# A change to a kernel

A Trainium2 kernel in raw Bass for eight cores. Each change is traced through the code before it is run; then its result is given, and at the end why.

## The reference

~~~python
import jax, jax.numpy as jnp
from jax import lax
import numpy as np
D_MODEL = 2048
BATCH = 8
SEQ = 2048
DEPTH = 4
CHUNK = 64
QBLK = 128
EPS = 1e-6
A_HEADS = 8
A_NOPE = 128
A_ROPE = 64
A_VDIM = 128
A_QLORA = 512
A_KVLORA = 256
ROPE_THETA = 10000.0
B_HEADS = 8
B_HDIM = 128
B_PREV = 8
B_BAND = (B_PREV + 1) * CHUNK
REL_CLIP = 128
SG_WIDTH = D_MODEL
SG_GROUPS = 8
SG_LEN = 128
A_WIDTH = A_HEADS * A_VDIM
B_WIDTH = B_HEADS * B_HDIM
AB_WIDTH = A_WIDTH + B_WIDTH
AB_IN = A_QLORA + A_KVLORA + A_ROPE + 3 * B_WIDTH + AB_WIDTH
N_EVEN = (DEPTH + 1) // 2
N_ODD = DEPTH // 2
kernel_name = "hybrid_mla_bandattn_gmlp_sandwich_adaln"
def rmsnorm(x, g):
    xf = x.astype(jnp.float32)
    y = xf * lax.rsqrt(jnp.mean(xf * xf, axis=-1, keepdims=True) + EPS)
    return y.astype(x.dtype) * g
def layernorm(x, g, b):
    xf = x.astype(jnp.float32)
    mu = jnp.mean(xf, axis=-1, keepdims=True)
    var = jnp.mean(jnp.square(xf - mu), axis=-1, keepdims=True)
    return ((xf - mu) * lax.rsqrt(var + EPS)).astype(x.dtype) * g + b
def rope(x, pos):
    half = x.shape[-1] // 2
    freqs = ROPE_THETA ** (-jnp.arange(half, dtype=jnp.float32) / half)
    ang = pos[:, None] * freqs[None, :]
    cos = jnp.cos(ang)[:, None, :].astype(x.dtype)
    sin = jnp.sin(ang)[:, None, :].astype(x.dtype)
    x1, x2 = x[..., :half], x[..., half:]
    return jnp.concatenate([x1 * cos - x2 * sin, x1 * sin + x2 * cos], axis=-1)
def chunk_causal_attention(q, k, v):
    bsz, s_len, h, dk = q.shape
    nb = s_len // QBLK
    scale = dk ** -0.5
    qb = q.reshape(bsz, nb, QBLK, h, dk).swapaxes(0, 1)
    kchunk = jnp.arange(s_len) // CHUNK
    def one(args):
        qi, i = args
        s = jnp.einsum('bqhd,bkhd->bhqk', qi, k, preferred_element_type=jnp.float32) * scale
        qchunk = (i * QBLK + jnp.arange(QBLK)) // CHUNK
        mask = kchunk[None, :] <= qchunk[:, None]
        p = jax.nn.softmax(jnp.where(mask, s, -jnp.inf), axis=-1)
        return jnp.einsum('bhqk,bkhd->bqhd', p.astype(v.dtype), v)
    o = lax.map(one, (qb, jnp.arange(nb)))
    return o.swapaxes(0, 1).reshape(bsz, s_len, h, v.shape[-1])
def chunk_band_attention(q, k, v, rel_table):
    bsz, s_len, h, d = q.shape
    nc = s_len // CHUNK
    scale = d ** -0.5
    pad = ((0, 0), (B_PREV * CHUNK, 0), (0, 0), (0, 0))
    kp = jnp.pad(k, pad)
    vp = jnp.pad(v, pad)
    rel = (B_PREV * CHUNK + jnp.arange(CHUNK))[:, None] - jnp.arange(B_BAND)[None, :]
    bias = rel_table[:, jnp.clip(rel, -REL_CLIP, REL_CLIP) + REL_CLIP].astype(jnp.float32)
    def one(i):
        qi = lax.dynamic_slice_in_dim(q, i * CHUNK, CHUNK, axis=1)
        kb = lax.dynamic_slice_in_dim(kp, i * CHUNK, B_BAND, axis=1)
        vb = lax.dynamic_slice_in_dim(vp, i * CHUNK, B_BAND, axis=1)
        s = jnp.einsum('bqhd,bkhd->bhqk', qi, kb, preferred_element_type=jnp.float32) * scale + bias[None]
        valid = (i - B_PREV) * CHUNK + jnp.arange(B_BAND) >= 0
        p = jax.nn.softmax(jnp.where(valid[None, None, None, :], s, -jnp.inf), axis=-1)
        return jnp.einsum('bhqk,bkhd->bqhd', p.astype(vb.dtype), vb)
    o = lax.map(one, jnp.arange(nc))
    return o.swapaxes(0, 1).reshape(bsz, s_len, h, d)
def mla_band_mixer(h, w_in, g_q, w_uq, g_kv, w_ukv, rel_table, w_out, pos):
    bsz, s_len, _ = h.shape
    z = h @ w_in
    o1 = A_QLORA
    o2 = o1 + A_KVLORA
    o3 = o2 + A_ROPE
    o4 = o3 + B_WIDTH
    o5 = o4 + B_WIDTH
    o6 = o5 + B_WIDTH
    cq, ckv, kr, bq, bk, bv, gate = jnp.split(z, [o1, o2, o3, o4, o5, o6], axis=-1)
    q = (rmsnorm(cq, g_q) @ w_uq).reshape(bsz, s_len, A_HEADS, A_NOPE + A_ROPE)
    q = jnp.concatenate([q[..., :A_NOPE], rope(q[..., A_NOPE:], pos)], axis=-1)
    kv = (rmsnorm(ckv, g_kv) @ w_ukv).reshape(bsz, s_len, A_HEADS, A_NOPE + A_VDIM)
    kr = rope(kr[:, :, None, :], pos)
    k = jnp.concatenate([kv[..., :A_NOPE], jnp.broadcast_to(kr, (bsz, s_len, A_HEADS, A_ROPE))], axis=-1)
    oa = chunk_causal_attention(q, k, kv[..., A_NOPE:]).reshape(bsz, s_len, A_WIDTH)
    shp = (bsz, s_len, B_HEADS, B_HDIM)
    ob = chunk_band_attention(bq.reshape(shp), bk.reshape(shp), bv.reshape(shp), rel_table)
    ob = ob.reshape(bsz, s_len, B_WIDTH)
    y = jnp.concatenate([oa, ob], axis=-1) * jax.nn.silu(gate)
    return y @ w_out
def spatial_gating_mixer(h, w_in, ln_g, ln_b, w_s, b_s, w_out):
    bsz, s_len, _ = h.shape
    u, v, gate = jnp.split(h @ w_in, 3, axis=-1)
    v = layernorm(v, ln_g, ln_b)
    n = s_len // SG_LEN
    dg = SG_WIDTH // SG_GROUPS
    v = v.reshape(bsz, n, SG_LEN, SG_GROUPS, dg)
    cpos = jnp.arange(SG_LEN) // CHUNK
    mask = cpos[None, :] <= cpos[:, None]
    ws = jnp.where(mask[None], w_s, jnp.zeros((), w_s.dtype))
    sv = jnp.einsum('gij,bnjgd->bnigd', ws, v) + b_s.T[:, :, None]
    y = u * sv.reshape(bsz, s_len, SG_WIDTH) * jax.nn.silu(gate)
    return y @ w_out
def setup_inputs(seed: int = 0) -> dict:
    key = jax.random.key(seed)
    ks = jax.random.split(key, 20)
    f32 = jnp.float32
    nrm = lambda k, shp, s: jax.random.normal(k, shp, f32) * s
    return {
        "x": nrm(ks[0], (BATCH, SEQ, D_MODEL), 1.0),
        "c": nrm(ks[1], (BATCH, D_MODEL), 1.0),
        "w_mod": nrm(ks[2], (DEPTH, D_MODEL, 3 * D_MODEL), 0.5 * D_MODEL ** -0.5),
        "b_mod": nrm(ks[3], (DEPTH, 3 * D_MODEL), 0.01),
        "g_pre": 1.0 + nrm(ks[4], (DEPTH, D_MODEL), 0.05),
        "g_post": 1.0 + nrm(ks[5], (DEPTH, D_MODEL), 0.05),
        "ab_w_in": nrm(ks[6], (N_EVEN, D_MODEL, AB_IN), D_MODEL ** -0.5),
        "a_g_q": 1.0 + nrm(ks[7], (N_EVEN, A_QLORA), 0.05),
        "a_w_uq": nrm(ks[8], (N_EVEN, A_QLORA, A_HEADS * (A_NOPE + A_ROPE)), A_QLORA ** -0.5),
        "a_g_kv": 1.0 + nrm(ks[9], (N_EVEN, A_KVLORA), 0.05),
        "a_w_ukv": nrm(ks[10], (N_EVEN, A_KVLORA, A_HEADS * (A_NOPE + A_VDIM)), A_KVLORA ** -0.5),
        "b_rel_bias": nrm(ks[11], (N_EVEN, B_HEADS, 2 * REL_CLIP + 1), 0.5),
        "ab_w_out": nrm(ks[12], (N_EVEN, AB_WIDTH, D_MODEL), AB_WIDTH ** -0.5),
        "sg_w_in": nrm(ks[13], (N_ODD, D_MODEL, 3 * SG_WIDTH), D_MODEL ** -0.5),
        "sg_ln_g": 1.0 + nrm(ks[14], (N_ODD, SG_WIDTH), 0.05),
        "sg_ln_b": nrm(ks[15], (N_ODD, SG_WIDTH), 0.01),
        "sg_w_s": nrm(ks[16], (N_ODD, SG_GROUPS, SG_LEN, SG_LEN), 0.5 * SG_LEN ** -0.5),
        "sg_b_s": 1.0 + nrm(ks[17], (N_ODD, SG_GROUPS, SG_LEN), 0.05),
        "sg_w_out": nrm(ks[18], (N_ODD, SG_WIDTH, D_MODEL), SG_WIDTH ** -0.5),
    }
def reference(x, c, w_mod, b_mod, g_pre, g_post, ab_w_in, a_g_q, a_w_uq, a_g_kv, a_w_ukv,
              b_rel_bias, ab_w_out, sg_w_in, sg_ln_g, sg_ln_b, sg_w_s, sg_b_s, sg_w_out):
    pos = jnp.arange(x.shape[1], dtype=jnp.float32)
    cs = jax.nn.silu(c)
    for l in range(DEPTH):
        mod = cs @ w_mod[l] + b_mod[l]
        shift, scale, gate = jnp.split(mod[:, None, :], 3, axis=-1)
        h = rmsnorm(x, g_pre[l]) * (1 + scale) + shift
        i = l // 2
        if l % 2 == 0:
            y = mla_band_mixer(h, ab_w_in[i], a_g_q[i], a_w_uq[i], a_g_kv[i], a_w_ukv[i],
                               b_rel_bias[i], ab_w_out[i], pos)
        else:
            y = spatial_gating_mixer(h, sg_w_in[i], sg_ln_g[i], sg_ln_b[i], sg_w_s[i],
                                     sg_b_s[i], sg_w_out[i])
        x = x + gate * rmsnorm(y, g_post[l])
    return x
~~~

## The kernel

This version passes the check below. Parts that the changes do not touch are left out, as marked.

~~~python
import numpy as np
from contextlib import ExitStack
import concourse.bass as bass
import concourse.mybir as mybir
from concourse.bass_utils import run_bass_kernel_spmd
F32 = mybir.dt.float32
BF16 = mybir.dt.bfloat16
AF = mybir.ActivationFunctionType
ALU = mybir.AluOpType
S = 2048
D = 2048
DEPTH = 4
# ... lines 13 to 34 left out
class Prog:
    NS = 16
    def __init__(self, nc, es):
        self.nc = nc
        self.sem = {e: es.enter_context(nc.semaphore("s_" + e)) for e in CE}
# ... lines 40 to 48 left out
        self.pend = {e: ([], [], []) for e in CE}
# ... lines 50 to 74 left out
    def op(self, eng, fn, r=(), w=(), wp=(), sig=True, dma=False):
# ... lines 76 to 79 left out
        wp = [u for t in wp for u in (t, *t.al)]
        mine = ()
        if eng != "pe":
            xs = [t for t in (*r, *w, *wp) if t.psum]
# ... lines 84 to 96 left out
        else:
            xs = ()
# ... lines 99 to 174 left out
def build(depth=DEPTH):
# ... lines 176 to 178 left out
        return nc.dram_tensor(name, list(shape), dt, kind="ExternalInput").ap()
    def dscr(name, shape, dt):
        return nc.dram_tensor(name, list(shape), dt).ap()
    x_in = din("x", [S, D])
# ... lines 183 to 206 left out
    XS = [dscr("XA", [S, D], F32), dscr("XB", [S, D], F32)]
# ... lines 208 to 210 left out
    with es:
        def sb(name, shape, dt):
            return es.enter_context(nc.sbuf_tensor(name, list(shape), dt))
        RG = [sb("RG0", [128, 32800], BF16), sb("RG1", [128, 32800], BF16)]
        G = [RG[r][:, 0:32768].rearrange("p (k t) -> p k t", t=2048) for r in range(2)]
        W = sb("W", [128, 16384], BF16)
        R = sb("R", [128, 11 * 2048 + 32], BF16)
# ... lines 218 to 220 left out
        st = sb("st", [128, 64], F32)
# ... lines 222 to 233 left out
        V_t = [cut_toks(516 * i, 516 * (i + 1)) for i in range(8)]
        GX_t = [Tok("GX%d" % i) for i in range(2)]
        PS_t = [Tok("PS%d" % i, psum=True) for i in range(8)]
# ... lines 237 to 241 left out
        X_t = {id(XS[0]): [Tok("XA%d" % i) for i in range(16)], id(XS[1]): [Tok("XB%d" % i) for i in range(16)],
# ... lines 243 to 245 left out
        def gt(r, ks, ts_):
            return [GT[r][k][t] for k in ks for t in ts_]
        T16 = range(16)
        def Rb(a, n):
            x = 32 if a >= 24 else 0
            assert a >= 24 or a + n <= 24
            return R[:, a * 512 + x:(a + n) * 512 + x]
        def Rf(a, n):
            return Rb(a, n).bitcast(F32)
        def RT(a, n):
            ks = []
            for k in range(a, a + n):
                if 16 <= k < 24:
                    ks += cut_toks(512 * (k - 16), 512 * (k - 15))
                else:
                    ks.append(Rt[k])
            return list(dict.fromkeys(ks))
# ... lines 263 to 268 left out
        def bank(b):
            return PS[:, b * 512:(b + 1) * 512]
# ... lines 271 to 275 left out
        def act(o, i, func, r, w=(), wp=(), bias=None, scale=None, accum=None):
            kw = {}
            if bias is not None:
                kw["bias"] = bias
            if scale is not None:
                kw["scale"] = scale
            if accum is not None:
                kw["accum_out"] = accum
            P.op("act", lambda e: e.activation(out=o, in_=i, func=func, **kw), r=r, w=w, wp=wp)
        def ts(eng, o, i, s1, s2, op0, op1, r, w=(), wp=()):
# ... lines 286 to 289 left out
        def stt(eng, o, i0, sc, i1, op0, op1, r, w=(), wp=()):
            P.op(eng, lambda e: e.scalar_tensor_tensor(o, i0, sc, i1, op0, op1), r=r, w=w, wp=wp)
        def tt(eng, o, i0, i1, op, r, w=(), wp=()):
            P.op(eng, lambda e: e.tensor_tensor(o, i0, i1, op), r=r, w=w, wp=wp)
        def cp(eng, o, i, r, w=(), wp=()):
            P.op(eng, lambda e: e.tensor_copy(o, i), r=r, w=w, wp=wp)
        def recip(o, i, r, w=(), wp=()):
            P.op("dve", lambda e: e.reciprocal(o, i), r=r, w=w, wp=wp)
        def mset(eng, o, val, w=(), wp=()):
            P.op(eng, lambda e: e.memset(o, val), w=w, wp=wp)
        def dma(q, o, i, r=(), w=(), wp=()):
            P.op(q, lambda e: e.dma_start(out=o, in_=i), r=r, w=w, wp=wp, dma=True)
# ... lines 302 to 308 left out
        def newst():
            si = rr["st"] % 8
            rr["st"] += 1
            return si * 8, [st_t[si]]
        def tile(t):
            return slice(t * 128, (t + 1) * 128)
        def rstd_of(c, s_, n, k=0):
            act(st[:, c + k + 1:c + k + 2], st[:, c + k:c + k + 1], AF.Sqrt, r=s_, w=s_, bias=EPS, scale=1.0 / n)
            recip(st[:, c + k + 2:c + k + 3], st[:, c + k + 1:c + k + 2], r=s_, w=s_)
            return st[:, c + k + 2:c + k + 3]
        def wload(view, src, toks):
            dma("pool", view, src.rearrange("(k p) c -> p k c", p=128), w=toks)
        def strip_rows(v):
            return v.rearrange("(j c) -> j c", c=512).unsqueeze(1).to_broadcast([4, 32, 512])
        class Mods:
            def __init__(self, thirds, nkc, bufs, hl, hlt, rt, rtt, lag):
                self.lag, self.clock, self.at = lag, 0, []
                self.hl, self.hlt = hl, hlt
                self.loads = [(th, j, kc) for th in thirds for j in range(4) for kc in range(0, 16, nkc)]
                self.nkc, self.bufs, self.rt, self.rtt = nkc, bufs, rt, rtt
                self.nl = 0
                self.nop = 0
                self.pend = None
                self.row = None
                self.total = len(self.loads) * nkc
            def left(self):
                return self.total - self.nop + (1 if self.pend or self.row else 0)
            def load(self):
                if self.nl < len(self.loads) and self.nl < self.nop // self.nkc + len(self.bufs):
                    (l, k), j, kc = self.loads[self.nl]
                    buf, toks = self.bufs[self.nl % len(self.bufs)]
                    c0 = k * 2048 + j * 512
                    wload(buf.rearrange("p (k c) -> p k c", c=512), w_mod[l, kc * 128:(kc + self.nkc) * 128, c0:c0 + 512], toks)
# ... lines 342 to 348 stand in the diff
                n = self.nop // self.nkc
                (l, k), j, kc = self.loads[n]
                q = self.nop % self.nkc
                kc += q
                buf, toks = self.bufs[n % len(self.bufs)]
                if j == 0 and kc == 8:
                    dma("sp", self.rt, strip_rows(b_mod[l, k * 2048:(k + 1) * 2048]), w=self.rtt)
                w = buf[:, q * 512:(q + 1) * 512]
                sc = ccol_t[:, kc:kc + 1]
                if kc == 0:
                    ts("dve", acc[:], w, sc, None, ALU.mult, None, r=toks + [c_t], w=[acc_t])
                else:
                    stt("dve", acc[:], w, sc, acc[:], ALU.mult, ALU.add, r=toks + [c_t, acc_t], w=[acc_t])
                self.nop += 1
                if kc == 15:
                    self.pend = ((l, k), j)
                    self.ready = False
                return True
            def prep(self):
                if self.pend is None or self.ready:
                    return False
                self.ready = True
                hi, lo = self.hl[:, 0:512], self.hl[:, 512:1024]
                cp("dve", hi, acc[:], r=[acc_t], w=self.hlt)
                tt("dve", lo, acc[:], hi, ALU.subtract, r=[acc_t] + self.hlt, wp=self.hlt)
                return True
# ... lines 375 to 387 left out
            def finish(self):
                if self.row is None or self.clock < self.row[2]:
                    return False
                l, k, _ = self.row
                self.row = None
                rt, rtt = self.rt, self.rtt
                if k == 1:
                    stt("dve", rt, rt, 1.0, acc[:], ALU.add, ALU.mult, r=[acc_t] + rtt, w=rtt)
                elif k == 2:
                    tt("dve", rt, rt, acc[:], ALU.mult, r=[acc_t] + rtt, w=rtt)
                dma("sp", MODROW[l, k].rearrange("(j c) -> j c", c=512), rt[0:128:32, :], r=rtt, w=[MR_t[l][k]])
                return True
        def rep_row(v):
            return v.unsqueeze(0).to_broadcast([128, v.shape[0]])
        def consts():
            dma("sp", ccol_t[:], ccol[:, :], wp=[c_t])
            dma("sp", crep_t[:], crep[:, :], wp=[c_t])
# ... lines 405 to 408 left out
        def b3(v):
            return v.rearrange("p (a b) -> p a b", b=256)
        def xbuf(t, hx):
            k = (t + 2) % 3
            if k == 2:
                return b3(Wf(16, 8)), WT(16, 8)
            if hx is None:
                return b3(Rf(24 + 8 * k, 8)), RT(24 + 8 * k, 8)
            return G[hx][:, 8 * k:8 * k + 8, 1024:1536].bitcast(F32), gt(hx, range(8 * k, 8 * k + 8), range(8, 12))
        def htbuf(t):
            k, a = HT_[t % 2]
            return (Rb(a, 4), RT(a, 4)) if k == "R" else (Wb(a, 4), WT(a, 4))
        def load_ab(l):
            dma("sp", Rf(A_KB, 8), rep_row(MODROW[l, 1]), r=[MR_t[l][1]], w=RT(A_KB, 8))
            dma("sp", Rf(B_KB, 8), rep_row(MODROW[l, 0]), r=[MR_t[l][0]], w=RT(B_KB, 8))
        def h_scale(x, xt, ht, htt):
            c, s_ = newst()
            act(b3(ht), x, AF.Square, r=xt, w=s_ + htt, accum=st[:, c:c + 1])
            rs = rstd_of(c, s_, D)
            stt("dve", x, x, rs, b3(Rf(A_KB, 8)), ALU.mult, ALU.mult, r=xt + s_ + RT(A_KB, 8), w=xt)
# ... lines 429 to 439 stand in the diff
                pt = PS_t[bs:bs + 4]
                x, xt = xbuf(t, hx)
                c, s_ = newst()
                act(G[yr][:, :, tile(t)], ps.rearrange("p (k c) -> p k c", c=128), AF.Square, r=pt, w=s_ + gt(yr, T16, [t]), accum=st[:, c:c + 1])
                rs = rstd_of(c, s_, D)
                stt("dve", ps, ps, rs, Rf(0, 8), ALU.mult, ALU.mult, r=s_ + RT(0, 8), w=pt)
                tt("dve", x, x, b3(ps), ALU.add, r=pt + xt, w=xt)
                dma("sp", b3(Xnext[tile(t), :]), x, r=xt, w=[X_t[id(Xnext)][t]])
            def chain_b(t):
                x, xt = xbuf(t, hx)
# ... lines 450 to 467 stand in the diff
                else:
                    if t >= 1:
                        chain_b(t - 1)
                        if t + 2 < 16:
                            loadx(t + 2)
            if not last:
                chain_b(15)
        def out_mm(yr, wout, t, cg, n, ym):
            b = 4 * (t % 2) + cg
            wv, wt = wout(cg, n)
            mm(bank(b), G[yr][:, ym[n], tile(t)], wv, n == 0, n == 15, r=[GT[yr][ym[n]][t]] + wt, w=[PS_t[b]], sig=(n == 15))
        YC = [0, 1, 2, 3, 4, 5, 6, 8, 9, 7, 10, 11, 12, 13, 14, 15]
        def load_lowrank_rows(i):
            dma("sp", Wf(28, 2), rep_row(a_g_q[i]), w=WT(28, 2))
            dma("sp", Wf(30, 1), rep_row(a_g_kv[i]), w=WT(30, 1))
        def load_lowrank_rest(i):
            wload(Wb(0, 10).rearrange("p (k c) -> p k c", c=320), ab_w_in[i, :, 512:832], WT(0, 10))
            for kc in range(4):
                dma("pool", Wb(12 + kc, 1).rearrange("p (h c) -> p h c", c=64),
                    a_w_uq[i, kc * 128:(kc + 1) * 128, :].rearrange("p (h c) -> p h c", c=192)[:, :, 128:192], w=WT(12 + kc, 1))
        def cq_tile(t, hr, yr, wcq, wcqt, late=None, split=None):
            b = nb() if split is None else split
# ... lines 490 to 492 left out
            sgt = gt(yr, [ch], range(4 * q, 4 * q + 4))
# ... lines 494 to 499 left out
            def rest():
                c, s_ = newst()
                act(sg, bank(b), AF.Square, r=[PS_t[b]], w=s_ + sgt, accum=st[:, c:c + 1])
                rs = rstd_of(c, s_, 512)
# ... lines 504 to 514 left out
        def ckv_pass(hr, yr):
            Y = G[yr]
# ... lines 517 to 526 left out
            def ckv(t):
# ... lines 528 to 532 left out
                c, s_ = newst()
# ... lines 534 to 536 left out
                act(tmp, bank(b)[:, 0:256], AF.Square, r=[PS_t[b]], w=s_ + tmt, accum=st[:, c:c + 1])
                rs = rstd_of(c, s_, 256)
                tt("dve", tmp[:, 0:64], kr, RC[:, cs], ALU.mult, r=[PS_t[b]] + RT(0, 4), w=tmt)
                tt("dve", tmp[:, 64:128].rearrange("p (a c) -> p a c", c=32), swap(kr.rearrange("p (a c) -> p a c", c=32)),
                   RS[:, cs].rearrange("p (a c) -> p a c", c=32), ALU.mult, r=[PS_t[b]] + RT(4, 4), wp=tmt)
                stt("dve", sv[:, 512:768], bank(b)[:, 0:256], rs, Wf(30, 1), ALU.mult, ALU.mult, r=[PS_t[b]] + s_ + WT(30, 1), wp=svt)
                both = sv[:, 768:1024].rearrange("p (a c) -> p a c", c=64)[:, 0:4:3, :]
                tt("pool", both, tmp[:, 0:64].unsqueeze(1).to_broadcast([128, 2, 64]), tmp[:, 64:128].unsqueeze(1).to_broadcast([128, 2, 64]), ALU.add,
                   r=tmt, wp=svt)
            def qr(t):
# ... lines 547 to 551 left out
                m1, m1t, m2, m2t = Rf(a1, 2), RT(a1, 2), Rf(a2, 2), RT(a2, 2)
                cs = slice(t * 64, (t + 1) * 64)
                pv = bank(b).rearrange("p (h c) -> p h c", c=64)
                tt("dve", m1.rearrange("p (h c) -> p h c", c=64), pv, RC[:, cs].unsqueeze(1).to_broadcast([128, 8, 64]), ALU.mult,
                   r=[PS_t[b]] + RT(0, 4), w=m1t)
                pw = bank(b).rearrange("p (h a c) -> p h a c", a=2, c=32)[:, :, ::-1, :]
                tt("dve", m2.rearrange("p (h a c) -> p h a c", a=2, c=32), pw,
                   RS[:, cs].rearrange("p (a c) -> p a c", c=32).unsqueeze(1).to_broadcast([128, 8, 2, 32]), ALU.mult,
                   r=[PS_t[b]] + RT(4, 4), w=m2t)
                tt("pool", sv[:, 0:512], m1, m2, ALU.add, r=m1t + m2t, wp=svt)
                dmaT(Y[:, 4:12, tile(t)], sv, r=svt, w=gt(yr, range(4, 12), [t]))
# ... lines 563 to 569 stand in the diff
            ROPE_C = [4, 5, 6, 7]
            yc = YC
            def ldg(n):
                a = 16 + 8 * (n % 2) if n < 8 else 16 + 4 * (n % 2)
# ... lines 574 to 585 left out
            def ldtb(m):
                a = 24 + 2 * (m % 2)
                v = Rf(a, 2)[:, 0:384]
                dma("sp", v, tb43[i, m], w=RT(a, 2))
                ts("dve", v, v, crep_t[:, i * 8 + m:i * 8 + m + 1], 128.0 ** 0.5, ALU.subtract, ALU.mult, r=RT(a, 2) + [c_t], w=RT(a, 2))
            SB, FB, OB = 2, 0, 5
            fb = {"busy": None, "last": 1}
# ... lines 593 to 618 left out
            def group(items, done):
                st_ = {}
                fs = []
# ... lines 622 to 649 left out
            def gate_fill(n, tg):
# ... lines 651 to 653 left out
                for j in range(4):
                    for kc in range(16):
                        def f(b, last, t=4 * tg + j, j=j, kc=kc):
                            mm(bank(b)[:, j * 128:(j + 1) * 128], H[:, kc, tile(t)], wv[:, kc, :], kc == 0, kc == 15,
                               r=gt(hr, [kc], [t]) + WT(a, 4), w=[PS_t[b]], sig=last)
                        items.append((f, 0.26))
                def done(b):
                    ta = 36 + 2 * (gk["k"] % 2)
                    gk["k"] += 1
                    th, tht = Rf(ta, 2), RT(ta, 2)
                    act(th, bank(b), AF.Tanh, r=[PS_t[b]], w=tht, scale=0.5)
                    later.append([3, b, lambda: stt("dve", Y[:, yc[n], tgs(tg)], th, 1.0, bank(b), ALU.add, ALU.mult, r=[PS_t[b]] + tht,
                                                    w=gt(yr, [yc[n]], range(4 * tg, 4 * tg + 4))), (n, tg)])
                    gate_done.add((n, tg))
# ... lines 668 to 672 left out
            def vbuf(n):
                p = n % 2
                if n >= 8 and (n - 8) % 4 < 2:
                    c0 = 14 * 2048 + 2064 * p
                    lin = gt(yr, [14, 15], T16) + [GX_t[yr]]
                    def vt(t):
                        o = 2064 * p + 129 * t
                        return lin[o // 128:(o + 128) // 128 + 1]
                    return RG[yr][:, c0:c0 + 2064].rearrange("p (t d) -> p t d", d=129), vt
                c0 = 8192 + 2064 * p
                return R[:, c0:c0 + 2064].rearrange("p (t d) -> p t d", d=129), lambda t: V_t[4 * p + t // 4]
# ... lines 684 to 690 stand in the diff
                    if which == "q":
                        wv, wt, nkc, rhs = Wb(wa + 4, 1).rearrange("p (k c) -> p k c", c=128), WT(wa + 4, 1), 4, rhs_cq
                    else:
                        wv, wt, nkc, rhs = Wb(wa + 5, 1).rearrange("p (k c) -> p k c", c=256)[:, :, 0:128], WT(wa + 5, 1), 2, rhs_ckv
# ... lines 695 to 705 stand in the diff
                items = []
                for j in range(4):
                    for kc in range(2):
                        def f(b, last, j=j, kc=kc):
                            t = 4 * tg + j
                            lv, lt = Y[:, 8 + kc, tile(t)], gt(yr, [8 + kc], [t])
# ... lines 712 to 718 stand in the diff
                items = []
                for j in range(2):
                    for kc in range(16):
                        def f(b, last, j=j, kc=kc):
                            t = 2 * t2 + j
                            mm(bank(b)[:, j * 256:(j + 1) * 256], H[:, kc, tile(t)], wv[:, kc, :], kc == 0, kc == 15,
                               r=gt(hr, [kc], [t]) + WT(24, 8), w=[PS_t[b]], sig=last)
                        items.append((f, 0.55))
                def done(b):
                    for x in range(2):
                        vv, vt = vbuf(8 + 2 * p + x)
                        o = vv[:, 2 * t2:2 * t2 + 2, 0:128]
                        i_ = bank(b).rearrange("p (j x d) -> p j x d", x=2, d=128)[:, :, x, :]
                        w = list(dict.fromkeys(vt(2 * t2) + vt(2 * t2 + 1)))
                        if x == 0:
                            act(o, i_, AF.Copy, r=[PS_t[b]], wp=w)
                        else:
                            cp("dve", o, i_, r=[PS_t[b]], wp=w)
                return group(items, done)
            def pause(c):
                return [(lambda: None, c)]
# ... lines 740 to 746 stand in the diff
                if n == 7:
                    return g[0] + g[1] + g[2] + g[3] + pause(3) + [(lambda: ldv(0), 0.0), (lambda: (twos(8), twos(9)), 0.0)] + fill_b(8)
                q = [qk_fill(n + 1, "q", tg) for tg in range(4)]
                k = [qk_fill(n + 1, "k", tg) for tg in range(4)]
                v = [va_fill(n + 1, tg) for tg in range(4)]
# ... lines 752 to 756 left out
            def fill_b(n):
                m = n - 8
                fs = []
                if m % 2 == 1:
                    for t2 in range(4, 8):
                        fs += vb_fill(m // 2, t2)
                    if m < 7:
                        fs.append((lambda: ldv(m // 2 + 1), 0.0))
                for tg in range(4):
                    fs += qk_fill(n, "q", tg) + qk_fill(n, "k", tg)
                    if m % 2 == 0 and m:
                        fs += vb_fill(m // 2, tg)
                    fs += gate_fill(n, tg)
                    if n == 15:
                        fs.append((lambda tg=tg: load_wout(tg), 0.0))
# ... lines 772 to 775 left out
            def fill_out():
                fs = []
# ... lines 778 to 852 left out
            def pv_stage(x):
                n, g, idx, nt, (kt, c0, c1, kind) = jobs[x]
                pt, ptt = ptb(x)
                vv, vt = vbuf(n)
                for j in range(c0 // 128, c1 // 128):
                    b = obank(n, g, j // 2)
                    o = bank(b)[:, (j % 2) * 129:(j % 2) * 129 + 129]
                    last = idx == qlast[n, g, j]
# ... lines 861 to 933 left out
            for x in range(nj + LA):
                if x < nj:
                    n = jobs[x][0]
                    if n != cur[0]:
# ... lines 938 to 945 left out
                            ldg(8)
                        if 7 <= n < 14:
                            ldg(n + 2)
                        if 7 <= n < 15:
# ... lines 950 to 955 stand in the diff
                    fq["hj"] += 1
                    pump(n, jobs[x][2], jobs[x][3])
                    poll(n, fq["hj"])
# ... lines 959 to 971 left out
        def wv_load(i, cg):
            a = 16 * (cg % 2)
            wload(Wb(a, 16).rearrange("p (k c) -> p k c", c=512), sg_w_in[i, :, 2048 + cg * 512:2048 + (cg + 1) * 512], WT(a, 16))
        def odd_layer(i, l, hr, mods, next_wcq):
            yr = 1 - hr
            H, Y = G[hr], G[yr]
            w_in = sg_w_in[i]
            BST = Rf(6, 2)
# ... lines 980 to 1022 left out
            def v_tile(cg, t):
# ... lines 1024 to 1028 left out
                s_, stt_ = tmpb()
                act(s_, bank(b), AF.Copy, r=[PS_t[b]], w=stt_)
                dma("sp", VR[tile(t), cg * 512:(cg + 1) * 512], s_, r=stt_, wp=[VR_t[t]])
# ... lines 1032 to 1044 left out
                dma("sp", Rf(a, 8), VR[tile(t), :], r=[VR_t[t]], w=RT(a, 8))
# ... lines 1046 to 1051 left out
            def mix(t):
                va = 24 + 4 * (t % 2)
                for q in range(4):
# ... lines 1055 to 1062 left out
                    for fc in fcs:
                        j = fc - 4 * q
                        src = bank(b)[:, j * 128:(j + 1) * 128]
# ... lines 1066 to 1086 left out
            def unit(fc, tg):
                u, ut, g, gtt = pair_views(fc // 2)
                cs = slice((fc % 2) * 128, (fc % 2 + 1) * 128)
                rs = slice(tg * 512, (tg + 1) * 512)
                bg = nb()
                bu = nb()
                for b, wv, wt in ((bg, g, gtt), (bu, u, ut)):
                    for kc in range(16):
                        mm(bank(b), wv[:, kc, cs], H[:, kc, rs], kc == 0, kc == 15, r=gt(hr, [kc], range(4 * tg, 4 * tg + 4)) + wt, w=[PS_t[b]], sig=(kc == 15))
# ... lines 1096 to 1099 left out
                if nd:
                    yv = Y[:, fc, tg * 512:tg * 512 + nd * 128]
                    yt = gt(yr, [fc], range(4 * tg, 4 * tg + nd))
                    tt("pool", sg[:, 0:nd * 128], sg[:, 0:nd * 128], yv, ALU.mult, r=sgt + yt, w=sgt)
                tt("dve", Y[:, fc, rs], bank(bu), sg, ALU.mult, r=[PS_t[bu]] + sgt, w=gt(yr, [fc], ts_))
                ug_done.add((fc, tg))
            state = {"mix": 0, "w": 0}
            M = Mods(mods, 2, [(Rb(8 + 2 * k, 2), RT(8 + 2 * k, 2)) for k in range(7)], Rb(22, 2), RT(22, 2), Rf(42, 2), RT(42, 2), 4)
            def pump(p, s, second=False):
                early = p < 3
                if not (early or p >= 6):
                    return
                M.clock += 1
                if (p, s) >= (0, 2):
                    for _ in range(1 if early else 2):
# ... lines 1115 to 1128 stand in the diff
                if not early or M.nl < 32:
                    M.load()
            def next_weights(p):
                if p + 1 < 4:
                    wv_load(i, p + 1)
                elif p + 1 < 12:
# ... lines 1135 to 1139 left out
            for p in range(12):
# ... lines 1141 to 1143 left out
                for s in range(steps):
# ... lines 1145 to 1160 left out
                    else:
# ... lines 1162 to 1177 left out
                        if state["mix"] < 16:
                            t = state["mix"]
# ... lines 1180 to 1184 left out
                            state["mix"] += 1
                    pump(p, s)
                if p == 2:
                    if M.pend is not None:
                        M.fin(nb())
                    M.clock += M.lag
                    M.finish()
                    assert M.nop == M.nkc * M.nl
            assert not M.left(), M.left()
        def startup():
            hr, yr = 0, 1
            H = G[hr]
            consts()
            ident = Rf(0, 1)[:, 0:128]
            dma("sp", ident, ident_in[:, :], w=RT(0, 1))
            mc = Rf(1, 1)[:, 0:48]
            dma("sp", mc, mcol[:, :], w=RT(1, 1))
            csc = Rb(2, 1)[:, 0:16]
# ... lines 1203 to 1210 stand in the diff
            junk, jt = Rb(4, 4), RT(4, 4)
            mq = [(j, third, h) for j in range(4) for third in (1, 0) for h in range(2)]
            def mbuf(k):
                j = k % 8
                if j < 4:
                    c, q = 8 * (j % 2), 2 + j // 2
                    return H[:, c:c + 8, q * 512:(q + 1) * 512], gt(hr, range(c, c + 8), range(4 * q, 4 * q + 4))
                v, toks = (Rb(8 * (j - 3), 8), RT(8 * (j - 3), 8)) if j < 6 else (Wb(8 * (j - 6), 8), WT(8 * (j - 6), 8))
                return v.rearrange("p (k c) -> p k c", c=512), toks
            def mod_load(k):
                j, third, h = mq[k]
                buf, toks = mbuf(k)
                c0 = third * 2048 + j * 512
                wload(buf, w_mod[0, h * 1024:(h + 1) * 1024, c0:c0 + 512], toks)
            def cols(k):
                j, third, h = mq[k]
                buf, toks = mbuf(k)
# ... lines 1228 to 1232 left out
                if h:
                    sl = slice(4 * j, 4 * j + 4)
                    o = (A if third else B)[:, sl]
                    tt("dve", o, bank(7)[:, c0:c0 + 4], mc[:, c0:c0 + 4], ALU.add, r=[PS_t[7]] + RT(1, 1), wp=[ab_tok[third]])
                    if third:
# ... lines 1238 to 1248 stand in the diff
            def turn(p, j):
                b = ev["banks"][ev["k"] % len(ev["banks"])]
                for q in range(2):
                    kc = 2 * j + q
# ... lines 1253 to 1259 stand in the diff
                    o = H[:, kc, p * 256:(p + 1) * 256]
                    i_ = bank(b)[:, q * 256:(q + 1) * 256]
                    w = gt(hr, [kc], [2 * p, 2 * p + 1])
                    if ev["k"] % 2:
                        act(o, i_, AF.Identity, r=[PS_t[b]] + ab_tok, w=w, bias=B[:, kc:kc + 1], scale=A[:, kc:kc + 1])
                    else:
                        ts("dve", o, i_, A[:, kc:kc + 1], B[:, kc:kc + 1], ALU.mult, ALU.add, r=[PS_t[b]] + ab_tok, w=w)
                ev["k"] += 1
            def cq(t, b):
                return cq_tile(t, hr, yr, WCQ, lambda kc: RT(28 + kc, 1), split=b)
# ... lines 1270 to 1273 left out
            for t in range(NF):
                loadx(t)
            load_lowrank_rows(0)
            for t in range(NF):
                scale(t)
            first = [cq(t, t) for t in range(NF)]
            for j in range(4):
                for k in range(4 * j, 4 * j + 4):
                    cols(k)
                    if k + 8 < 16:
                        mod_load(k + 8)
                for p in range(NF // 2):
                    turn(p, 2 * j)
                for p in range(NF // 2):
                    turn(p, 2 * j + 1)
                    if j < 3:
                        for t in (2 * p, 2 * p + 1):
                            for _ in range(2):
                                first[t][0].pop(0)()
                for t in range(NF):
                    while len(first[t][0]) > 12 - 4 * j:
                        first[t][0].pop(0)()
# ... lines 1296 to 1306 stand in the diff
            for p in range(3, 9):
                c0 = cq(2 * p - 2, 6) if p > 3 else None
                c1 = cq(2 * p - 1, 7) if p > 3 else None
                for j in range(8):
# ... lines 1311 to 1316 left out
                        for _ in range(4):
                            c[0].pop(0)()
                        if not c[0]:
                            c[1]()
# ... lines 1321 to 1326 stand in the diff
            startup()
            Xcur = x_in
            hr = 0
            for l in range(depth):
                yr = 1 - hr
                i = l // 2
                last = l + 1 == depth
                Xnext = out if last else XS[(l + 1) % 2]
                if l % 2 == 0:
                    mods = ([(l, 2)] + ([] if last else [(l + 1, 1)]), [] if last else [(l + 1, 0)])
                    if l:
                        late = []
                        rr["bank"] = 0
                        for t in range(16):
                            cq_tile(t, hr, yr, G[yr][:, :, 1536:2048], lambda kc: gt(yr, [kc], range(12, 16)), late)
                        for f in late:
                            f()
                        dma("sp", Rf(0, 4), ropec[:, :], w=RT(0, 4))
# ... lines 1345 to 1354 stand in the diff
                    if not last:
                        def nw(r):
                            wload(G[r][:, :, 1536:2048], ab_w_in[i + 1, :, 0:512], gt(r, T16, range(12, 16)))
                    odd_layer(i, l, hr, mods, nw)
                    if not last:
                        load_lowrank_rows(i + 1)
                    def wo(cg, n):
                        if cg < 2:
                            return G[hr][:, n, cg * 512:(cg + 1) * 512], gt(hr, [n], range(4 * cg, 4 * cg + 4))
                        if cg == 2:
                            return Rb(24 + n, 1), RT(24 + n, 1)
                        return Wb(n, 1), WT(n, 1)
                    boundary(l, yr, range(16), wo, (3, 2, 0, 1), Xcur, Xnext, last, odd=True)
                    if not last:
                        load_lowrank_rest(i + 1)
                hr = yr
                Xcur = Xnext
        whole()
        fin_ = {}
        for t in X_t[id(out)]:
            _merge(fin_, t.w)
        P.stream["sp"].append((fin_, None, None))
# ... lines 1377 to 1451 left out
~~~

## The check

Each version is built for the chip and then run in the instruction-level simulator with its race detector on. The run must end, and the outputs must be finite and agree with the reference within bounds. A version can fail by a data race, a semaphore race, a deadlock, NaN or inf, wrong values, a read of memory that it has not written, or a refusal by the build. The simulator fills memory that was never written with NaN and refuses most reads of bytes that still belong to an earlier tile.

## Change 1, to the kernel above

~~~diff
--- before.py
+++ after.py
@@ -342,7 +342,9 @@
                     self.nl += 1
                     self.at.append(self.clock)
             def op(self):
-                if self.pend is not None or self.row is not None or self.nop == self.total or self.nop // self.nkc >= self.nl:
+                if self.row is not None or self.nop == self.total or self.nop // self.nkc >= self.nl:
+                    return False
+                if self.pend is not None and (not self.ready or self.pend[1] == 3 or self.nop % 16 == 15):
                     return False
                 if self.clock < self.at[self.nop // self.nkc] + self.lag:
                     return False
@@ -429,11 +431,13 @@
         def h_shift(x, xt, ht, htt, hr, t):
             tt("dve", b3(ht), x, b3(Rf(B_KB, 8)), ALU.add, r=xt + RT(B_KB, 8), w=htt)
             dmaT(G[hr][:, :, tile(t)], ht, r=htt, w=gt(hr, T16, [t]))
-        def boundary(l, yr, ym, wout, corder, Xcur, Xnext, last, begun=None, odd=False):
+        def load_tile(t, hx, Xcur):
+            x, xt = xbuf(t, hx)
+            dma("sp", x, b3(Xcur[tile(t), :]), r=[X_t[id(Xcur)][t]], w=xt)
+        def boundary(l, yr, ym, wout, corder, Xcur, Xnext, last, begun=None, odd=False, mid=None):
             hx = 1 - yr if odd else None
             def loadx(t):
-                x, xt = xbuf(t, hx)
-                dma("sp", x, b3(Xcur[tile(t), :]), r=[X_t[id(Xcur)][t]], w=xt)
+                load_tile(t, hx, Xcur)
             def chain_a(t):
                 bs = 4 * (t % 2)
                 ps = PS[:, bs * 512:(bs + 4) * 512]
@@ -450,18 +454,41 @@
                 ht, htt = htbuf(t)
                 h_scale(x, xt, ht, htt)
                 h_shift(x, xt, ht, htt, yr, t)
-            loadx(0)
+            def chain_last(t):
+                bs = 4 * (t % 2)
+                x, xt = xbuf(t, hx)
+                c, s_ = newst()
+                for k, cg in enumerate(corder):
+                    for n in range(16):
+                        out_mm(yr, wout, t, cg, n, ym)
+                    act(Rb(40 + cg, 1), bank(bs + cg), AF.Square, r=[PS_t[bs + cg]], w=RT(40 + cg, 1), wp=s_, accum=st[:, c + k:c + k + 1])
+                tt("dve", st[:, c:c + 2], st[:, c:c + 2], st[:, c + 2:c + 4], ALU.add, r=s_, w=s_)
+                tt("dve", st[:, c + 4:c + 5], st[:, c:c + 1], st[:, c + 1:c + 2], ALU.add, r=s_, w=s_)
+                rs = rstd_of(c + 4, s_, D)
+                for cg in range(4):
+                    b = bs + cg
+                    xv = x[:, 2 * cg:2 * cg + 2, :]
+                    stt("dve", bank(b), bank(b), rs, Rf(0, 8)[:, cg * 512:(cg + 1) * 512], ALU.mult, ALU.mult, r=s_ + RT(0, 8), w=[PS_t[b]])
+                    tt("dve", xv, xv, b3(bank(b)), ALU.add, r=[PS_t[b]] + (xt if cg == 0 else []), w=xt if cg == 0 else (), wp=xt if cg else ())
+                    dma("sp", b3(Xnext[tile(t), cg * 512:(cg + 1) * 512]), xv, r=xt, wp=[X_t[id(Xnext)][t]])
+            if odd:
+                loadx(0)
             dma("sp", Rf(0, 8), rep_row(MODROW[l, 2]), r=[MR_t[l][2]], w=RT(0, 8))
             loadx(1)
-            loadx(2)
-            if not last:
-                load_ab(l + 1)
             for t in range(16):
-                bs = 4 * (t % 2)
+                if last and t == 15:
+                    chain_last(t)
+                    break
                 for cg in corder:
                     for n in range(begun.get(cg, 0) if begun and t == 0 else 0, 16):
                         out_mm(yr, wout, t, cg, n, ym)
                 chain_a(t)
+                if t == 0:
+                    loadx(2)
+                    if not last:
+                        load_ab(l + 1)
+                if t == 3 and mid is not None:
+                    mid()
                 if last:
                     if t + 3 < 16:
                         loadx(t + 3)
@@ -563,7 +590,7 @@
             for t in range(16):
                 ckv(t)
                 qr(t)
-        def even_layer(i, l, hr, mods, lowrank, wout):
+        def even_layer(i, l, hr, mods, lowrank, wout, first_x):
             yr = 1 - hr
             H, Y = G[hr], G[yr]
             w_in = ab_w_in[i]
@@ -684,7 +711,7 @@
             def twos(n):
                 vv, vt = vbuf(n)
                 mset("dve", vv[:, :, 128:129], 2.0, w=list(dict.fromkeys(x for t in T16 for x in vt(t))))
-            def qk_fill(n, which, tg):
+            def qk_fill(n, which, tg, eng="dve"):
                 a = qbuf(n) if which == "q" else kbuf(n)
                 if n < 8:
                     wa = 16 + 8 * (n % 2)
@@ -695,11 +722,10 @@
                 else:
                     wa = 4 * (n % 2) + (0 if which == "q" else 8)
                     wv, wt, nkc, rhs = Wb(wa, 4).rearrange("p (k c) -> p k c", c=128), WT(wa, 4), 16, rhs_h
-                eng = "dve"
                 def done(b):
                     evac(eng, Rb(a, 4)[:, tgs(tg)], b, slice(0, 512), RT(a + tg, 1))
                 return proj(nkc, wv, wt, rhs, tg, done)
-            def va_fill(n, tg):
+            def va_fill(n, tg, eng="dve"):
                 wa = 16 + 8 * (n % 2)
                 wv = Wb(wa + 5, 1).rearrange("p (k c) -> p k c", c=256)[:, :, 128:256]
                 vv, vt = vbuf(n)
@@ -712,7 +738,11 @@
                             mm(bank(b)[:, j * 128:(j + 1) * 128], lv, wv[:, kc, :], kc == 0, kc == 1, r=lt + WT(wa + 5, 1), w=[PS_t[b]], sig=last)
                         items.append((f, 0.35))
                 def done(b):
-                    cp("dve", vv[:, 4 * tg:4 * tg + 4, 0:128], bank(b).rearrange("p (t d) -> p t d", d=128), r=[PS_t[b]], wp=V_t[4 * (n % 2) + tg])
+                    o, i_ = vv[:, 4 * tg:4 * tg + 4, 0:128], bank(b).rearrange("p (t d) -> p t d", d=128)
+                    if eng == "act":
+                        act(o, i_, AF.Copy, r=[PS_t[b]], wp=V_t[4 * (n % 2) + tg])
+                    else:
+                        cp("dve", o, i_, r=[PS_t[b]], wp=V_t[4 * (n % 2) + tg])
                 return group(items, done)
             def vb_fill(p, t2):
                 wv = Wb(24, 8).rearrange("p (k c) -> p k c", c=256)
@@ -740,7 +770,7 @@
             def fill_pre():
                 fs = []
                 for tg in range(4):
-                    fs += qk_fill(0, "q", tg) + qk_fill(0, "k", tg) + va_fill(0, tg)
+                    fs += qk_fill(0, "q", tg, "act") + qk_fill(0, "k", tg) + va_fill(0, tg, "act" if tg < 2 else "dve")
                 return fs
             def fill_a(n):
                 g = [gate_fill(n, tg) for tg in range(4)]
@@ -950,6 +980,7 @@
                             ldtb(n + 1 - 8)
                         if n == 15:
                             flush(lambda e: True)
+                            first_x()
                         fq.update(fl=fill_a(n) if n < 8 else fill_b(n + 1) if n < 15 else fill_out(), em=0.0, n=n, hj=0)
                         fq["tot"] = sum(c for _, c in fq["fl"])
                     s_stage(x)
@@ -1115,14 +1146,15 @@
                         M_load(early)
                 if (p, s) < (0, 8):
                     return
-                if M.finish() or M.prep():
+                if M.finish():
+                    return
+                if M.prep():
+                    state["w"] = 0
                     return
                 if M.pend is not None:
                     state["w"] += 1
-                    if state["w"] >= (1 if early else 2):
+                    if state["w"] >= (6 if early else 4):
                         M.fin(nb())
-                        state["w"] = 0
-                    return
                 for _ in range(2 if early else 3):
                     M.op()
             def M_load(early):
@@ -1203,8 +1235,15 @@
             cp("dve", csc, ccol_t[:], r=[c_t], w=RT(2, 1))
             xs = {}
             for t in range(16):
-                k = (6, 7)[t] if t < 2 else (t - 2) % 6
-                xs[t] = (RG[yr][:, k * 4096:(k + 1) * 4096].bitcast(F32), gt(yr, [2 * k, 2 * k + 1], T16))
+                if 8 <= t < 10:
+                    c = 8 * (t - 8)
+                    xs[t] = (H[:, c:c + 8, 1536:2048].bitcast(F32), gt(hr, range(c, c + 8), range(12, 16)))
+                elif 10 <= t < 12:
+                    a = 8 * (t - 9)
+                    xs[t] = (b3(Rf(a, 8)), RT(a, 8))
+                else:
+                    k = (6, 7)[t] if t < 2 else t - 2 if t < 8 else t - 12
+                    xs[t] = (b3(RG[yr][:, k * 4096:(k + 1) * 4096].bitcast(F32)), gt(yr, [2 * k, 2 * k + 1], T16))
             NF = 6
             A, B = ab_t[:, 0:16], ab_t[:, 16:32]
             WCQ = Rb(28, 16).rearrange("p (k c) -> p k c", c=512)
@@ -1238,11 +1277,11 @@
                         stt("dve", o, o, 1.0, mc[:, 32 + 4 * j:36 + 4 * j], ALU.add, ALU.mult, r=[ab_tok[1]] + RT(1, 1), w=[ab_tok[1]])
             def loadx(t, after=()):
                 x, xt = xs[t]
-                dma("sp", x, x_in[tile(t), :], r=[X_t[id(x_in)][t]] + list(after), w=xt)
+                dma("sp", x, b3(x_in[tile(t), :]), r=[X_t[id(x_in)][t]] + list(after), w=xt)
             def scale(t):
                 x, xt = xs[t]
                 c, s_ = newst()
-                act(junk, x, AF.Square, r=xt, w=s_ + jt, accum=st[:, c:c + 1])
+                act(b3(junk), x, AF.Square, r=xt, w=s_ + jt, accum=st[:, c:c + 1])
                 rs = rstd_of(c, s_, D)
                 ts("dve", x, x, rs, None, ALU.mult, None, r=xt + s_, w=xt)
             ev = {"k": 0, "banks": (6, 7)}
@@ -1253,7 +1292,7 @@
                     for i in range(2):
                         x, xt = xs[2 * p + i]
                         o = bank(b)[:, (2 * q + i) * 128:(2 * q + i + 1) * 128]
-                        src = x[:, kc * 128:(kc + 1) * 128]
+                        src = x[:, kc // 2, (kc % 2) * 128:(kc % 2 + 1) * 128]
                         P.op("pe", lambda e, o=o, src=src: e.transpose(o, src, ident), r=xt + RT(0, 1), w=[PS_t[b]], sig=(q == 1 and i == 1))
                 for q in range(2):
                     kc = 2 * j + q
@@ -1296,11 +1335,10 @@
                     if j == 3:
                         first[t][1]()
                 if j == 2:
-                    loadx(6, mbuf(13)[1][:1])
-                    loadx(7, mbuf(14)[1][:1])
-            for t in range(8, 12):
-                loadx(t)
-            load_lowrank_rest(0)
+                    loadx(6, mbuf(14)[1][:1])
+                    loadx(7, mbuf(15)[1][:1])
+                    for t in range(8, 12):
+                        loadx(t)
             scale(6)
             scale(7)
             ev.update(k=0, banks=range(6))
@@ -1321,6 +1359,8 @@
                 if p < 5:
                     loadx(2 * p + 6)
                     loadx(2 * p + 7)
+                if p == 5:
+                    load_lowrank_rest(0)
             dma("sp", Rf(0, 4), ropec[:, :], w=RT(0, 4))
             dma("sp", Rf(4, 4), ropes[:, :], w=RT(4, 4))
         def whole():
@@ -1345,10 +1385,8 @@
                         dma("sp", Rf(4, 4), ropes[:, :], w=RT(4, 4))
                     def wo(cg, n):
                         return G[hr][:, n, cg * 512:(cg + 1) * 512], gt(hr, [n], range(4 * cg, 4 * cg + 4))
-                    begun = even_layer(i, l, hr, mods, lambda: ckv_pass(hr, yr), wo)
-                    if not last:
-                        wv_load(i, 0)
-                    boundary(l, yr, YC, wo, (0, 1, 2, 3), Xcur, Xnext, last, begun)
+                    begun = even_layer(i, l, hr, mods, lambda: ckv_pass(hr, yr), wo, lambda: load_tile(0, None, Xcur))
+                    boundary(l, yr, YC, wo, (0, 1, 2, 3), Xcur, Xnext, last, begun, mid=None if last else lambda: wv_load(i, 0))
                 else:
                     mods = [(l, 2)] + ([] if last else [(l + 1, 1), (l + 1, 0)])
                     nw = None
~~~

### Trace

1. Hunks in order.
- `Mods.op`: may run while `pend` is set, if ready, not j=3 and not at the sixteenth op (`acc`, `hl`, `rt`).
- `load_tile`, `boundary`: loadx(0) only when odd; loadx(2) and `load_ab` after tile 0; `mid` at t=3; new `chain_last` for tile 15 (banks 4..7, R units 40..43, an `st` slot).
- `even_layer`: new argument `first_x`.
- `qk_fill`, `va_fill`: `eng` argument, "act" for part of head 0.
- Job loop: `first_x()` at n==15 writes W units 16..23.
- Odd `pump`: fin at w>=6 or w>=4, no return after it.
- Startup `xs`: tiles 8, 9 in H columns 1536..2047, tiles 10, 11 in R, tiles 12..15 in RG[yr]; 3-D views.
- `loadx`, `scale`, `turn`: 3-D forms.
- Startup loop: loadx(6), loadx(7) get other `after` tokens; loadx(8..11) move into `if j == 2`; `load_lowrank_rest(0)` moves to p==5.
- `whole`: passes `first_x` and `mid`.

2. `op`. Can `acc` be overwritten while still needed? `prep` copies it to `hl` as hi and lo before `ready` permits ops. The next op with kc==0 writes `acc` on the same engine under `acc_t`. The j==3 case is blocked by `self.pend[1] == 3` while `pend` is set, and then by `self.row` until the `finish` that reads `acc`. A second `pend` cannot overwrite the first, because `self.nop % 16 == 15` blocks it. The body of `fin` is left out.

3. The pump schedule, taking 16 steps for each of p=0..2 (the step count is left out). Loads begin at pump 2 and ops at pump 8, two per pump. nop=16 at pump 15, prep at 16, ops 17..24 with fin at 22 (w=6). Then nop=32 at 24, prep at 25, fin at 31, nop=48 at 33, prep at 34, fin at 40, nop=64 at 42, prep at 43. At pump 47 w is 4, so `pend` survives to the end of p==2, where `if M.pend is not None: M.fin(nb())` takes it. nl is capped at 32, so `M.nop == M.nkc * M.nl` gives 64 = 64. In the late part a quarter of a third costs about 7 pumps, against 9 before, so the final `left` assert is not brought closer.

4. `boundary`. Is x tile 2 loaded before use? loadx(2) follows chain_a(0), and its reader is chain_a(2). `load_ab` comes before chain_b(0), which runs at t=1. In the last layer loadx(3) follows loadx(2), and t=15 breaks before any load. Even tile 0 goes to `Wf(16, 8)` at n==15: the last gate weights, `ldg(15)`, sit in units 20..23 and are read by `fill_b(15)`, installed at n=14. Whether the remaining fills are drained before the switch is in lines left out; a fill already issued is held by the WT tokens.

5. `chain_last`. The four accums go to c..c+3, the sum to c+4, sqrt and reciprocal to c+5 and c+6, all inside an eight-column slot. `Rb(43, 1)` ends at 22560, which is exactly R's width. The `stt` has one PSUM tensor input, the bank, with `Rf(0, 8)` in SBUF, and writes fp32, which the PSUM rules of the Trainium skill allow. For cg>0 the read of `xv` is not listed in `r`, but the cg==0 add on the same engine already waited for the load through `xt`. The four output DMAs use `wp` on `X_t`, and the end merges `t.w`; how `wp` merges is left out, though `VR_t` is filled the same way.

6. `va_fill` with "act" writes bf16 to SBUF from PSUM by a Copy, under the same V token. `evac` with "act" rests on a definition left out.

7. Startup shapes: `H[:, c:c+8, 1536:2048].bitcast(F32)` is [128, 8, 256], and `b3(Rf(a, 8))` is the same. `src` at kc=5 is x[:, 2, 128:256], flat 640..767, equal to kc*128. These agree.

8. Startup space: do the new homes of tiles 8..11 hold anything live at the moved loads? In `mbuf`, j = k % 8. The second round is k=10 at H chunks 0..7, columns 1536..2047; k=11 at chunks 8..15 there; k=12 with j=4 at `Rb(8*(j-3), 8)` = R units 8..15; k=13 at R units 16..23; k=14 and k=15 at W units 0..7 and 8..15. Tiles 8, 9 thus land on mbuf(10), mbuf(11). Tile 10 has a = 8*(10-9) = 8, R units 8..15; tile 11 has a = 16, R units 16..23. Those are mbuf(12) and mbuf(13).

9. The loop by hand.
- j=0: cols(0..3), mod_load(8..11).
- j=1: cols(4..7), mod_load(12..15), so R 8..15 receives `w_mod` block 12 and R 16..23 block 13.
- j=2: cols(8..11), with no more loads since k+8 >= 16. At the end of this pass, `if j == 2:` now runs loadx(8), loadx(9), loadx(10), loadx(11).
- j=3: cols(12..15).

Tiles 8, 9 are safe, as cols(10) and cols(11) are already issued. loadx(10) and loadx(11) are issued before cols(12) and cols(13), the only readers of blocks 12 and 13. No reload exists.

10. Could a token push the load behind cols(12)? `w=xt` with RT(8, 8) orders it after accesses already recorded: mod_load(12) and older ones. cols(12) is recorded later, so it waits for loadx(10) and reads x. The `after` of loadx(7), mbuf(15), is a W token that also belongs to an already issued load. So this is an ordered overwrite, neither a race nor a deadlock.

11. What the bytes give. Tile 10 is raw fp32 from `x_in`, not yet scaled, while `cols` takes the buffer as bf16 with its 512-wide columns. Every second bf16 is the low half of an fp32 normal, whose bits are close to random; about 1 in 256 has an all-ones exponent, so NaN or inf. A block has 128 × 2048 such halves, roughly a thousand bad weights, spread over all its columns. Each output of cols(12) and cols(13) contracts 1024 rows, about half of them holding low halves, so a few NaN or inf enter nearly every sum. k=12, 13 have j=3, third=1, h=0 and 1, so the result goes to `A`'s columns 12..15.

12. Reach: `turn(p, 6)` and `turn(p, 7)` scale H chunks 12..15 by those columns. H feeds every projection of layer 0, so NaN spreads to all outputs. The moved `load_lowrank_rest(0)` at p==5 writes W 0..9 and 12..15 after the `cols` readers and closes.

13. Weighing: the overwrite of modulation blocks 12 and 13 by x tiles 10 and 11 is certain on every schedule. The bytes were written and ordered, so neither the race detector nor an uninitialised-memory check should fire first. Non-finite values are expected in `A`, with finite wrong values as the lesser chance. The forecast is a failure by NaN or inf.

Verdict before the run: it produces NaN or inf (chance of passing: 4 in 100).

### Result

The version produced NaN or inf.

~~~text
NonfiniteError: R has 36 nan elements, 0.2197265625%
~~~

## Trying a fix

Steps 9 to 11 found it: 36 NaN at 0.2197265625% means 16384 elements, likely one 128 by 128 bf16 slice of R, near the 32 that `cols(12)` or `cols(13)` would meet. Tiles 10 and 11 must load after the readers; their homes can stay.

~~~diff
--- before.py
+++ after.py
@@ -1338,6 +1338,8 @@
                     loadx(6, mbuf(14)[1][:1])
                     loadx(7, mbuf(15)[1][:1])
-                    for t in range(8, 12):
+                    for t in range(8, 10):
                         loadx(t)
+            for t in range(10, 12):
+                loadx(t)
             scale(6)
             scale(7)
~~~

After the loop, `cols(12)` and `cols(13)` are recorded, so the write tokens of R units 8 to 23 hold both loads behind those reads. Tiles 8 and 9 keep their early loads, since `cols(10)` and `cols(11)` already precede them. No space is added, and `turn(5, j)` still comes later. The remaining risk is a second fault the NaN hid, in left-out lines around `first_x`, `evac` or `chain_last`; a pass is likelier. Chance of passing: 88 in 100.

The patched version passed the check.

The run confirms the cause and the cure, though not on a chip: tiles 10 and 11 now load after the weights' readers. The slice named in the cause is a reading of left-out lines, marked likely. Tiles 8 and 9 stay early. No hunk was tested alone.

## Why change 1 failed

The rule comes from the code: a buffer may be refilled only after its last reader has been issued, because the tokens order later accesses behind earlier ones. Before the change tiles 8 to 11 lived in `RG[yr]` and were loaded after the j loop, so the weights in R were not at risk from them.

A chip would be harmed too, since the order is in the program: the code settles that the wrong bytes are multiplied (not run).

The trace in hindsight. Steps 8 to 10 decided it: the addresses, the loop by hand, and the ordered overwrite that neither races nor hangs.

Step 11 is false in "spread over all its columns" and "about half of them holding low halves". Low halves alternate along the free dimension, so they fill every second column in all 1024 contracted rows. About half the sums meet roughly four NaN or inf each, and the others none, so "nearly every sum" is false as well.

Step 13 has "Non-finite values are expected in `A`"; the message names R, the weights that are read before `A` is written.

Steps 2, 4, 5 and 6 left doubts on unprinted lines (`fin`, the drained fills, `wp` merging, `evac`). The patched version passes with all of them unchanged. Step 3 assumed sixteen pumps per p.

To carry over. When a change gives a staging buffer's bytes to a new tile or moves a tile's load earlier, list the buffer's remaining readers by loop trip and confirm that the load is issued after the last one; dependency tokens will faithfully order a wrong overwrite.
